# A change to a kernel

A Trainium2 kernel in Tile. Each change is traced through the code before it is run; then its result is given, and at the end why.

## The inputs

From the reference program:

~~~python
D_MODEL = 1024
BATCH = 1
SEQ = 1024
DEPTH = 2
DEC_BATCH = 1
DEC_SEQ = 32
PAST_LEN = 256
CHUNK = 64
Q_BLOCK = 128
PLE_DIM = 256
D_FF = 4 * D_MODEL
MLA_HEADS = 8
MLA_NOPE = 64
MLA_ROPE = 32
MLA_V = 64
MLA_Q_LORA = 384
MLA_KV_LORA = 256
MLA_SCALE = (MLA_NOPE + MLA_ROPE) ** -0.5
RET_HEADS = 8
RET_DK = 32
RET_DV = 64
D_MIX = MLA_HEADS * MLA_V + RET_HEADS * RET_DV
ROPE_THETA = 10000.0
EPS = 1e-6
NEG = -1e30
IN_SPLITS = (MLA_Q_LORA, MLA_KV_LORA, MLA_ROPE, RET_HEADS * RET_DK, RET_HEADS * RET_DK,
             RET_HEADS * RET_DV, RET_HEADS * RET_DV)
D_IN = sum(IN_SPLITS)
kernel_name = "hybrid_mla_retention_streaming_step"
_drawn_inputs = setup_inputs
def setup_inputs(seed: int = 0) -> dict:
    key = jax.random.key(seed)
    ks = jax.random.split(key, 24)
    f32 = jnp.float32
    def nrm(k, shape, scale=1.0):
        return jax.random.normal(k, shape, f32) * scale
    def gain(k, shape):
        return 1.0 + 0.05 * jax.random.normal(k, shape, f32)
    return {
        'x_prompt': nrm(ks[0], (BATCH, SEQ, D_MODEL)),
        'x_sample': nrm(ks[1], (DEC_BATCH, DEC_SEQ, D_MODEL)),
        'cache_ckv': nrm(ks[2], (DEPTH, DEC_BATCH, PAST_LEN, MLA_KV_LORA)),
        'cache_krope': nrm(ks[3], (DEPTH, DEC_BATCH, PAST_LEN, MLA_ROPE)),
        'state_ret': nrm(ks[4], (DEPTH, DEC_BATCH, RET_HEADS, RET_DK, RET_DV)),
        'p_prompt': nrm(ks[5], (DEPTH, BATCH, SEQ, PLE_DIM)),
        'p_sample': nrm(ks[6], (DEPTH, DEC_BATCH, DEC_SEQ, PLE_DIM)),
        'norm_mix_w': gain(ks[7], (DEPTH, D_MODEL)),
        'w_in': nrm(ks[8], (DEPTH, D_MODEL, D_IN), D_MODEL ** -0.5),
        'q_norm_w': gain(ks[9], (DEPTH, MLA_Q_LORA)),
        'w_uq': nrm(ks[10], (DEPTH, MLA_Q_LORA, MLA_HEADS * (MLA_NOPE + MLA_ROPE)), MLA_Q_LORA ** -0.5),
        'kv_norm_w': gain(ks[11], (DEPTH, MLA_KV_LORA)),
        'w_ukv': nrm(ks[12], (DEPTH, MLA_KV_LORA, MLA_HEADS * (MLA_NOPE + MLA_V)), MLA_KV_LORA ** -0.5),
        'ret_gn_w': gain(ks[13], (DEPTH, RET_HEADS * RET_DV)),
        'w_out': nrm(ks[14], (DEPTH, D_MIX, D_MODEL), D_MIX ** -0.5),
        'norm_ffn_w': gain(ks[15], (DEPTH, D_MODEL)),
        'w_ff1': nrm(ks[16], (DEPTH, D_MODEL, D_FF), D_MODEL ** -0.5),
        'w_ff2': nrm(ks[17], (DEPTH, D_FF, D_MODEL), D_FF ** -0.5),
        'norm_ple_w': gain(ks[18], (DEPTH, D_MODEL)),
        'w_ple_gate': nrm(ks[19], (DEPTH, D_MODEL, D_MODEL), D_MODEL ** -0.5),
        'w_ple_proj': nrm(ks[20], (DEPTH, PLE_DIM, D_MODEL), PLE_DIM ** -0.5),
        'final_norm_w': gain(ks[21], (D_MODEL,)),
    }
def setup_inputs(seed=0):
    import zlib
    import numpy as np
    out = dict(_drawn_inputs(seed))
    spreads = {}
    factors = {'q_norm_w': 8.0, 'norm_ple_w': 7.07}
    for name, (base, spread) in spreads.items():
        noise = np.random.default_rng([zlib.crc32(name.encode()), seed]).standard_normal(out[name].shape)
        drawn = base * np.exp(spread * noise) if base else spread * noise
        out[name] = __import__('jax').numpy.asarray(drawn.astype(out[name].dtype))
    for name, factor in factors.items():
        out[name] = (out[name] * factor).astype(out[name].dtype)
    return out
~~~

## The kernel

This version passes the check below. Parts that the changes do not touch are left out, as marked.

~~~python
import heapq
import math
from contextlib import ExitStack
import numpy as np
import concourse.bass as bass
import concourse.tile as tile
from concourse import mybir
from concourse._compat import with_exitstack
from concourse.masks import make_identity
F16 = mybir.dt.float16
F32 = mybir.dt.float32
AF = mybir.ActivationFunctionType
ALU = mybir.AluOpType
AX = mybir.AxisListType
P = 128
D = 1024
SEQ = 1024
DSEQ = 32
PAST = 256
NTOK = SEQ + DSEQ
DEPTH = 2
KT = D // P
QL = 384
KVL = 256
RP = 32
NH = 8
NOPE = 64
DV = 64
RDK = 32
EPS = 1e-6
PLE = 256
DFF = 4096
SA = 32.0
SW = 64.0
UN = 1.0 / (SA * SW)
SQ = 2.0
SK = 8.0
SV = 16.0
SP = math.log(1024.0)
SCALE = (NOPE + RP) ** -0.5
ESC = SCALE / (SQ * SK)
RQ = 4.0
RK = 8.0
RO = RQ * RK * SV
SST = RK * SV
WARM = 44
TILES = [(i * P, P) for i in range(SEQ // P)] + [(SEQ, DSEQ)]
GROUPS = [(0, 384), (384, 384), (768, 288)]
HALF = NTOK // 2
PG = [(i * 176, 176) for i in range(3)]
PW = [(i * 264, 264) for i in range(2)]
PROD = {1: 0, 2: 1, 3: 6, 4: 2, 5: 3, 6: 4, 7: 5}
C_COS, C_SIN, C_DEC, C_G128, C_GIN, C_GP, C_GS, C_MASK, C_N = 0, 288, 576, 592, 594, 596, 598, 600, 728
H_BLK, H_A, H_B, H_N = 0, 512, 640, 704
V_MIX, V_FFN, V_PLE, V_GN, V_L = 0, 8, 16, 24, 28
V_FIN = DEPTH * V_L
V_N = V_FIN + 8
U_Q, U_KV, U_UQ, U_RET, U_UKV, U_OUT, U_FF1, U_FF2, U_GATE, U_PROJ = 0, 8, 16, 22, 46, 50, 66, 130, 194, 210
U_L = 214
class Model:
    COST = {"dve": (0.07, 1 / 960), "act": (0.13, 1 / 1350), "pool": (0.1, 1 / 480)}
    LAG = {"dve": 0.17, "act": 0.16, "pool": 0.08, "pe": 0.24}
    def __init__(self):
        self.free = {"dve": 0.0, "act": 0.0, "pool": 0.0, "pe": 0.0, "dma": 0.0}
        self.write = {}
        self.read = {}
        self.used = {}
        self.pool = {}
    def new(self, tag, bufs, tile):
        ago = self.pool.setdefault(tag, [])
        ts = sorted((self.used.get(n, 0.0) for n in ago), reverse=True)
        if len(ts) >= bufs:
            self.read[tile.name] = {(0, 1 << 30): (ts[bufs - 1], "")}
        ago.append(tile.name)
        del ago[:-4 * bufs]
        return tile
# ... lines 77 to 92 left out
    def late(table, ap, eng):
        d = table.get(ap.name)
        if not d:
            return 0.0
        t = 0.0
        for lo, hi in Model.spans(ap):
            for (a, b), (x, by) in d.items():
                if x > t and by != eng and a <= hi and lo <= b:
                    t = x
        return t
    def ready(self, eng, ins, outs=()):
        t = 0.0
        for ap in ins:
            t = max(t, self.late(self.write, ap, eng))
        for ap in outs:
            t = max(t, self.late(self.write, ap, eng), self.late(self.read, ap, eng))
        return t
    def run(self, eng, ins, outs, cost, lag=None, start=0.0):
        t = max(start, self.free[eng], self.ready(eng, ins, outs))
        self.free[eng] = e = t + cost
        lag = self.LAG[eng] if lag is None else lag
        for table, aps in ((self.read, ins), (self.write, outs)):
            for ap in aps:
                d = table.setdefault(ap.name, {})
                for sp in self.spans(ap):
                    if sp not in d or d[sp][0] <= e + lag:
                        d[sp] = (e + lag, eng)
                self.used[ap.name] = max(e + lag, self.used.get(ap.name, 0.0))
        return e
class Op:
    def __init__(self, engine, name, args, kw, lead=0.3):
        self.engine, self.name, self.args, self.kw, self.lead = engine, name, args, kw, lead
    def when(self):
        ins, outs, _ = self.engine.parts(self.args, self.kw)
        m = self.engine.model
        return max(m.ready(self.engine.kind, ins, outs), m.free[self.engine.kind]) - self.lead
    def emit(self):
        getattr(self.engine, self.name)(*self.args, **self.kw)
class Need:
    def __init__(self, model, *aps, lead=0.0):
        self.model, self.aps, self.lead = model, aps, lead
    def when(self):
        return self.model.ready("pe", self.aps) - self.lead
    def emit(self):
        pass
class Engine:
    def __init__(self, engine, kind, model, keep, ordered):
        self.engine, self.kind, self.model, self.keep, self.ordered = engine, kind, model, keep, ordered
        self.q = Lazy(self)
    @staticmethod
    def parts(args, kw):
        aps = [a for a in args if isinstance(a, bass.AP)]
        out = kw["out"] if "out" in kw else aps.pop(0)
        ins = aps + [a for k, a in kw.items() if k not in ("out", "accum_out") and isinstance(a, bass.AP)]
        outs = [out] + ([kw["accum_out"]] if "accum_out" in kw else [])
        return ins, outs, max(a.free_size() if callable(a.free_size) else a.free_size for a in ins + [out])
    def __getattr__(self, name):
        f = getattr(self.engine, name)
        def emit(*args, **kw):
            ins, outs, n = self.parts([a.ap() if not isinstance(a, bass.AP) and hasattr(a, "mls") else a for a in args], kw)
            c0, c1 = Model.COST[self.kind]
            self.model.run(self.kind, ins, outs, c0 + n * c1)
            x = f(*args, **kw)
            if self.ordered[0]:
                self.keep(x)
            return x
        return emit
class Lazy:
    def __init__(self, engine):
        self.engine = engine
    def __getattr__(self, name):
        return lambda *args, lead=0.3, **kw: Op(self.engine, name, args, kw, lead)
class Pipe:
    def __init__(self):
        self.now = 0.0
        self.n = 0
        self.q = []
    def push(self, t, gen, op):
        heapq.heappush(self.q, (t, self.n, gen, op))
        self.n += 1
    def spawn(self, gen, delay=0.0):
        self.push(self.now + delay, gen, None)
    def _step(self):
        t, _, gen, op = heapq.heappop(self.q)
        self.now = now = max(self.now, t)
        while True:
            if callable(op):
                if not op():
# ... lines 181 to 195 left out
    def poll(self):
        while self.q and self.q[0][0] <= self.now:
            self._step()
    def wait(self, done):
        t = self.now
        while not done():
            self._step()
            if self.now - t > 500:
                raise RuntimeError("no progress")
    def drain(self):
        while self.q:
            self._step()
    def later(self, *steps):
        def run():
            for x in steps:
                if callable(x):
                    x()
                else:
                    yield x
        self.spawn(run())
@with_exitstack
def kernel_body(ctx, tc, xT, pT, wts, vecs, qnw, kvnw, cf, ch, cckT, ckrT, st_in,
                       yT, ckv_p, kr_p, st_p, ckv_s, kr_s, st_s):
    nc = tc.nc
    cpool = ctx.enter_context(tc.tile_pool(name="cpool", bufs=1))
    arena = ctx.enter_context(tc.tile_pool(name="arena", bufs=24))
    wpool = ctx.enter_context(tc.tile_pool(name="wpool", bufs=14))
    spool = ctx.enter_context(tc.tile_pool(name="spool", bufs=2))
    tpool = ctx.enter_context(tc.tile_pool(name="tpool", bufs=12))
    ppool = ctx.enter_context(tc.tile_pool(name="ppool", bufs=2))
    mpool = ctx.enter_context(tc.tile_pool(name="mpool", bufs=8))
    ps_mm = ctx.enter_context(tc.tile_pool(name="ps_mm", bufs=2, space=bass.MemoryType.PSUM))
    ps_mx = ctx.enter_context(tc.tile_pool(name="ps_mx", bufs=2, space=bass.MemoryType.PSUM))
    ps_st = ctx.enter_context(tc.tile_pool(name="ps_st", bufs=2, space=bass.MemoryType.PSUM))
    ps_o = ctx.enter_context(tc.tile_pool(name="ps_o", bufs=2, space=bass.MemoryType.PSUM))
    pipe = Pipe()
    model = Model()
    def bank(kind):
        pool = {"mm": ps_mm, "mx": ps_mx, "st": ps_st, "o": ps_o}[kind]
        return model.new(kind, 2, pool.tile([P, 512], F32, tag=kind, name=kind))
    def slot(name):
        return arena.tile([P, 2, NTOK], F16, tag="a", name=name)
    def T(name="t"):
        return model.new("t", 12, tpool.tile([P, HALF], F32, tag="t", name=name))
    live = [0]
    def hold(n):
        live[0] += n
    def room(n):
        return live[0] + n <= 11
    def U2(name="u"):
        u = T(name)
        return u[:, 0:256], u[:, 256:512]
    def PT(name="p"):
        return model.new("t", 12, tpool.tile([P, 2, 512], F16, tag="t", name=name))
    def M(name="m"):
        return mpool.tile([P, 16], F32, tag="m", name=name)
# ... lines 252 to 255 left out
    def dma(out, in_):
        model.run("dma", [in_], [out], in_.nbytes() / 180e3 + 0.05, 2.0, pipe.now)
        nc.sync.dma_start(out=out, in_=in_)
    def pe(out, ins, cost):
        pipe.now = model.run("pe", ins, [out], cost)
    def mm(out, lhsT, rhs, start, stop, skip=False):
        keep(nc.tensor.matmul(out, lhsT, rhs, start=start, stop=stop, skip_group_check=skip))
        n = 1
        for d in rhs.shape[1:]:
            n *= d
        pe(out, (lhsT, rhs), max(25.0, (4 if rhs.dtype == F32 else 1) * n / 2.4 + 2.5) / 1000.0)
    def tr(out, in_, ident):
        keep(nc.tensor.transpose(out, in_, ident))
        pe(out, (in_, ident), 0.11)
    h = cpool.tile([P, KT, NTOK], F32, name="h")
    vec = cpool.tile([P, V_N], F32, name="vec")
    c = cpool.tile([P, C_N], F32, name="c")
    c16 = cpool.tile([P, H_N], F16, name="c16")
    wfirst = []
    for g0, gn in [(0, P), (P, P), (2 * P, 384), (640, 416)]:
# ... lines 276 to 279 left out
        if g0 == P:
            for k in range(KT):
                if k % 2 == 0:
                    stage = arena.tile([P, 2, 528], F32, tag="a", name="stage")
# ... lines 284 to 287 left out
    id32 = cpool.tile([P, P], F32, name="id32")
    make_identity(nc, id32)
    id16 = cpool.tile([P, P], F16, name="id16")
    dve.tensor_copy(id16, id32)
    ones = cpool.tile([P, P], F32, name="ones")
    dve.memset(ones, 1.0)
    pw = cpool.tile([P, 8], F32, name="pw")
    dve.memset(pw, -0.5)
    cosT = c[:, C_COS:C_COS + 288].rearrange("p (t d) -> p t d", t=9)
    sinT = c[:, C_SIN:C_SIN + 288].rearrange("p (t d) -> p t d", t=9)
    mask = c[:, C_MASK:C_MASK + P]
    blk = c16[:, H_BLK:H_BLK + 512].rearrange("p (h n) -> p h n", h=4)
    am = c16[:, H_A:H_A + P]
    bm = c16[:, H_B:H_B + 64]
    def vcol(i):
        return vec[:, i:i + 1]
    def split_a(hi, lo, src, scale):
        act.activation(hi, src, AF.Copy, scale=scale)
        dve.scalar_tensor_tensor(lo, src, scale, hi, op0=ALU.mult, op1=ALU.subtract)
    wcount = [0]
    def load_unit(layer, u, n=512, s=None, w=None):
        if s is None:
            s = spool.tile([P, 512], F32, tag="s", name="s")
            dma(out=s[:, :n], in_=wts[layer, u, :, 0:n])
        if w is None:
            w = wpool.tile([P, 2, 512], F16, tag="w", name="w")
        wcount[0] += 1
        if wcount[0] % 3 == 0:
            dve.tensor_scalar(w[:, 0, :n], s[:, :n], SW, None, op0=ALU.mult)
        else:
            act.activation(w[:, 0, :n], s[:, :n], AF.Copy, scale=SW)
        dve.scalar_tensor_tensor(w[:, 1, :n], s[:, :n], SW, w[:, 0, :n],
                                       op0=ALU.mult, op1=ALU.subtract)
        return w
    def three(ps, pairs, start=True, stop=True, poll=False):
        n = len(pairs)
        for i, (ah, al, bh, bl) in enumerate(pairs):
            mm(ps, ah, bh, start=(start and i == 0), stop=False)
            mm(ps, ah, bl, start=False, stop=False)
            mm(ps, al, bh, start=False, stop=(stop and i == n - 1))
            if poll and i < n - 1:
                pipe.poll()
    def rstd_small(dst, src, n, eps, rows):
        pool.tensor_scalar(src[:rows, :n], src[:rows, :n], eps, None, op0=ALU.add)
        pool.tensor_tensor(dst[:rows, :n], src[:rows, :n], pw[:rows, :n], op=ALU.pow)
    def norm_first(t, xs):
        t0, tn = TILES[t]
        sq = [T("sq0"), T("sq1")]
        sv = [a[:, :512].rearrange("p (k n) -> p k n", k=4)[:, :, :tn] for a in sq]
        for i in range(2):
            act.activation(sv[i], h[:, 4 * i:4 * i + 4, t0:t0 + tn], AF.Square)
        yield
        ps = bank("mx")
        for k in range(KT):
            mm(ps[:tn, 0:1], sq[k // 4][:, (k % 4) * P:(k % 4) * P + tn], ones[:, 0:1], start=(k == 0), stop=(k == 7))
        rs = M("rs")
        dve.tensor_scalar(rs[:tn, 0:1], ps[:tn, 0:1], 1.0 / D, EPS, op0=ALU.mult, op1=ALU.add)
        pool.tensor_tensor(rs[:tn, 1:2], rs[:tn, 0:1], pw[:tn, 0:1], op=ALU.pow)
        diag = T("diag")
        dve.tensor_scalar(diag[:tn, :tn], id32[:tn, :tn], rs[:tn, 1:2], SA, op0=ALU.mult, op1=ALU.mult)
        yield
        pb = bank("mx")
        mm(pb[:, :tn], ones[:tn, :], diag[:tn, :tn], start=True, stop=True)
        ys = [T("y0"), T("y1")]
        for k in range(KT):
            y = ys[k // 4][:, (k % 4) * P:(k % 4) * P + tn]
            dve.scalar_tensor_tensor(y, h[:, k, t0:t0 + tn], vcol(V_MIX + k), pb[:, :tn],
                                           op0=ALU.mult, op1=ALU.mult)
            hi = xs[k][:, 0, t0:t0 + tn]
            act.activation(hi, y, AF.Copy, scale=1.0)
            pool.tensor_tensor(xs[k][:, 1, t0:t0 + tn], y, hi, op=ALU.subtract)
        yield
    def halves(a):
        return a.rearrange("p (s t) -> p s t", s=2)
    def norm_chain(g, wbase, done, xs=None, ops=None, final=None, fin=None):
        a, w = PG[g]
        n = 2 * w
        yield lambda: room(4)
        hold(4)
        acc = [T("acc0"), T("acc1")]
        left = [2]
        def squares(z):
            ac = acc[z]
            for k in range(z, KT, 2):
                yield lambda: fin is None or k in fin
                hv = halves(h[:, k])[:, :, a:a + w]
                if k < 2:
                    yield act.q.activation(halves(ac[:, :n]), hv, AF.Square)
                else:
                    sq = T("sq")
                    yield act.q.activation(halves(sq[:, :n]), hv, AF.Square)
                    yield dve.q.tensor_tensor(ac[:, :n], ac[:, :n], sq[:, :n], op=ALU.add)
            left[0] -= 1
        for z in range(2):
            pipe.spawn(squares(z))
        yield lambda: left[0] == 0
        hold(-2)
        yield Need(model, acc[0][:, :n], acc[1][:, :n])
        tl = [(o, min(P, n - o)) for o in range(0, n, P)]
        nt = len(tl)
        ps = bank("mx")
        rs = M("rs")
        pool.memset(rs, 1.0)
        for j, (o, tn) in enumerate(tl):
            mm(ps[:tn, j:j + 1], acc[0][:, o:o + tn], ones[:, 0:1], start=True, stop=False)
            mm(ps[:tn, j:j + 1], acc[1][:, o:o + tn], ones[:, 0:1], start=False, stop=True)
        hold(-2)
        lr = tl[-1][1]
        yield dve.q.tensor_scalar(rs[:, :nt - 1], ps[:, :nt - 1], 1.0 / D, EPS, op0=ALU.mult, op1=ALU.add)
        yield dve.q.tensor_scalar(rs[:lr, nt - 1:nt], ps[:lr, nt - 1:nt], 1.0 / D, EPS, op0=ALU.mult, op1=ALU.add)
        yield pool.q.tensor_tensor(rs[:, 4:4 + nt], rs[:, :nt], pw[:, :nt], op=ALU.pow)
        yield lambda: room(2)
        hold(2)
        diag = T("diag")
        for j, (o, tn) in enumerate(tl):
            yield dve.q.tensor_scalar(diag[:tn, o:o + tn], id32[:tn, :tn], rs[:tn, 4 + j:5 + j],
                                      1.0 if final is not None else SA, op0=ALU.mult, op1=ALU.mult)
        yield Need(model, diag[:, :n])
        pb = bank("mx")
        for j, (o, tn) in enumerate(tl):
            mm(pb[:, o:o + tn], ones[:tn, :], diag[:tn, o:o + tn], start=True, stop=True)
        rb = T("rb")
        act.activation(rb[:, :n], pb[:, :n], AF.Copy, scale=1.0)
        hold(-1)
        hv = lambda k: halves(h[:, k])[:, :, a:a + w]
        rbv = halves(rb[:, :n])
        left = [KT if ops is None else KT // 2]
        def one(k):
            y = T("y")
            yield dve.q.scalar_tensor_tensor(halves(y[:, :n]), hv(k), vcol(wbase + k), rbv, op0=ALU.mult, op1=ALU.mult)
            if final is not None:
                dma(out=halves(final[k * P:(k + 1) * P])[:, :, a:a + w], in_=halves(y[:, :n]))
            else:
                hi, lo = (halves(xs[k][:, i])[:, :, a:a + w] for i in range(2))
                yield act.q.activation(hi, halves(y[:, :n]), AF.Copy, scale=1.0)
                yield (dve if k % 2 else pool).q.tensor_tensor(lo, halves(y[:, :n]), hi, op=ALU.subtract)
            hold(-1)
            left[0] -= 1
        def four(k):
            R1, R2, R3 = T("r1"), T("r2"), T("r3")
            for kk, r in ((k, R1), (k + 4, R2)):
                yield dve.q.scalar_tensor_tensor(halves(r[:, :n]), hv(kk), vcol(wbase + kk), rbv, op0=ALU.mult, op1=ALU.mult)
            y11, y21, s3, y12, y22, s1 = (r[:, i * w:i * w + w] for r in (R1, R2) for i in range(3))
            s2, s4 = R3[:, :w], R3[:, w:2 * w]
            yield dve.q.tensor_tensor(s1, y21, y22, op=ALU.add)
            yield dve.q.tensor_tensor(s3, y11, y21, op=ALU.subtract)
            parts = [4]
            def split(*args):
                yield from split_ops(ops[k], *args)
                parts[0] -= 1
            pipe.spawn(split((0, 5), R1.rearrange("p (o t) -> p o t", o=3)[:, ::2], a, w, pool))
            yield pool.q.tensor_tensor(s2, s1, y11, op=ALU.subtract)
            pipe.spawn(split((3,), s1, a, w, dve))
            yield pool.q.tensor_tensor(s4, y12, s2, op=ALU.subtract)
            pipe.spawn(split((4, 6), halves(R3[:, :n]), a, w, dve))
            pipe.spawn(split((1, 2), halves(R2[:, :n]), a, w, pool))
            yield lambda: parts[0] == 0
            hold(-3)
            left[0] -= 1
        for k in range(left[0]):
            need = 1 if ops is None else 3
            yield lambda: room(need)
            hold(need)
            pipe.spawn(one(k) if ops is None else four(k))
        yield lambda: left[0] == 0
        hold(-1)
        done.add(g)
    def split_ops(op, which, src, a, w, eng):
        if len(which) == 2:
            sl = op["p"][which]
            hi, lo = sl[:, 0, :, a:a + w], sl[:, 1, :, a:a + w]
        else:
            sl = op["o"][which[0]]
            hi, lo = sl[:, 0, a:a + w], sl[:, 1, a:a + w]
        yield act.q.activation(hi, src, AF.Copy, scale=1.0)
        yield eng.q.tensor_tensor(lo, src, hi, op=ALU.subtract)
        for o in which:
            op["n"][o].update(range(a // 88, (a + w) // 88))
    PAIRS_X = ((0, 5), (1, 2), (4, 6), (3,))
    PAIRS_R = ((0, 1), (2, 3), (4, 5), (6,))
    def operands(name, nk, pairs):
        out, single = [], None
        for k in range(nk):
            op = {"p": {}, "o": {}, "n": [set() for _ in range(7)]}
            for pr in pairs:
                if len(pr) == 2 or k % 2 == 0:
                    sl = slot(f"{name}{k}{pr[0]}").rearrange("p a (o t) -> p a o t", o=2)
                if len(pr) == 2:
                    op["p"][pr] = sl
                    op["o"][pr[0]], op["o"][pr[1]] = sl[:, :, 0], sl[:, :, 1]
                else:
                    single = sl if k % 2 == 0 else single
                    op["o"][pr[0]] = single[:, :, k % 2]
            out.append(op)
        return out
    def stage(layer, u):
        b11 = spool.tile([P, 512], F32, tag="s", name="s")
        dma(out=b11, in_=wts[layer, u])
        st2 = arena.tile([P, 2, HALF], F32, tag="a", name="stage")
        dma(out=st2[:, :, :512], in_=wts[layer, u + 2:u + 4].rearrange("u p n -> p u n"))
        b21 = spool.tile([P, 512], F32, tag="s", name="s")
        dma(out=b21, in_=wts[layer, u + 1])
        return b11, b21, st2[:, 0, :512], st2[:, 1, :512]
    wlive = [0]
    def put(W, i, src):
        yield lambda: wlive[0] < 14
        wlive[0] += 1
        w = wpool.tile([P, 2, 512], F16, tag="w", name="w")
        yield act.q.activation(w[:, 0], src, AF.Copy, scale=SW, lead=0.1)
        yield dve.q.scalar_tensor_tensor(w[:, 1], src, SW, w[:, 0], op0=ALU.mult, op1=ALU.subtract, lead=0.1)
        W[i] = w
    def load_group(W, staged, gap, after):
        b11, b21, b12, b22 = staged
        yield lambda: room(2)
        hold(2)
        t1, t2 = T("t1")[:, :512], T("t2")[:, :512]
        def ops():
            yield pool.q.tensor_tensor(t1, b12, b11, op=ALU.subtract)
            yield pool.q.tensor_tensor(t2, b22, t1, op=ALU.subtract)
            yield lambda: 2 in W
            yield pool.q.tensor_tensor(b21, b21, t2, op=ALU.subtract)
            yield pool.q.tensor_tensor(b12, b22, b12, op=ALU.subtract)
            W["t"] = True
        pipe.spawn(ops())
        for i, src in ((1, b11), (2, b21), (5, t1), (6, t2), (3, b22), (7, b12), (4, b21)):
            if i in (7, 4):
                yield lambda: "t" in W
            yield from put(W, i, src)
            yield 0.0
        hold(-2)
        after()
    def ready(i, W, X, a, w):
        cols = set(range(a // 88, (a + w) // 88))
        return i in W and all(cols <= x["n"][PROD[i]] for x in X)
    def prod(ps, i, W, o, X, a, w, start):
        n = len(X)
        pipe.wait(lambda: ready(i, W, X, a, w))
        for k in range(n):
            wh, wl = (W[i][:, z, o + k * P:o + k * P + P] for z in range(2))
            xh, xl = (X[k]["o"][PROD[i]][:, z, a:a + w] for z in range(2))
            mm(ps[:, :w], wh, xh, start=start and k == 0, stop=False, skip=not start)
            mm(ps[:, :w], wh, xl, start=False, stop=False, skip=not start)
            mm(ps[:, :w], wl, xh, start=False, stop=k == n - 1, skip=not start)
            if k < n - 1:
                pipe.poll()
    tail = [None]
    def flush():
        f, tail[0] = tail[0], None
        if f:
            f()
    def arrive(W, X, a, w):
        if not ready(1, W, X, a, w):
            flush()
        pipe.wait(lambda: ready(1, W, X, a, w))
    acnt = [0]
    def abank():
        acnt[0] += 1
        return bank("o" if acnt[0] % 2 else "st")
    def stt(out, a, s, b, op0=ALU.mult, op1=ALU.add, eng=None):
        (eng or dve).scalar_tensor_tensor(out, a, s, b, op0=op0, op1=op1)
    def unit_c(W, X, a, w, A, t1, c12, c22, c21, f11, fm, f22, f12, f21, free=0):
        E, F = bank("mm"), bank("mx")
        prod(A, 1, W, 0, X, a, w, True)
        act.activation(t1, A[:, :w], AF.Copy, scale=UN)
        pipe.poll()
        flush()
        prod(E, 6, W, 0, X, a, w, True)
        stt(c12, E[:, :w], UN, t1)
        pipe.poll()
        prod(F, 5, W, 0, X, a, w, True)
        stt(c22, F[:, :w], UN, t1)
        pipe.poll()
        prod(A, 2, W, 0, X, a, w, False)
        f11(A)
        fm()
        pipe.poll()
        prod(E, 7, W, 0, X, a, w, False)
        stt(c22, E[:, :w], UN, c22)
        f22()
        pipe.poll()
        prod(F, 3, W, 0, X, a, w, False)
        stt(c12, F[:, :w], UN, c12)
        f12()
        def last():
            prod(E, 4, W, 0, X, a, w, False)
            stt(c21, E[:, :w], UN, t1)
            f21()
            wlive[0] -= free
            pipe.poll()
        tail[0] = last
        pipe.poll()
    def ff1_unit(W, X, a, w, op, free):
        arrive(W, X, a, w)
        pipe.wait(lambda: room(4))
        hold(4)
        R = [T("r1"), T("r2"), T("r3"), T("r4")]
        R1, R2, R3, R4 = R
        def sq(x):
            stt(x, x, 0.0, x, op0=ALU.max, op1=ALU.mult)
        def f11(A):
            act.activation(R1[:, :w], A[:, :w], AF.Relu, scale=UN)
        parts = [4]
        def split(*args):
            yield from split_ops(op, *args)
            parts[0] -= 1
            if parts[0] == 0:
                hold(-4)
        def f22():
            pipe.later(act.q.activation(R2[:, :w], R2[:, :w], AF.Relu), act.q.activation(R2[:, :w], R2[:, :w], AF.Square))
        def f12():
            def rest():
                yield dve.q.scalar_tensor_tensor(R1[:, :2 * w], R1[:, :2 * w], 0.0, R1[:, :2 * w], op0=ALU.max, op1=ALU.mult)
                yield from split((0, 1), halves(R1[:, :2 * w]), a, w, pool)
            pipe.spawn(rest())
        def f21():
            sq(R4[:, w:2 * w])
            def rest():
                yield pool.q.tensor_tensor(R2[:, w:2 * w], R4[:, w:2 * w], R2[:, :w], op=ALU.add)
                pipe.spawn(split((2, 3), halves(R2[:, :2 * w]), a, w, dve))
                yield pool.q.tensor_tensor(R3[:, w:2 * w], R1[:, :w], R4[:, w:2 * w], op=ALU.subtract)
                yield pool.q.tensor_tensor(R3[:, :w], R2[:, w:2 * w], R1[:, :w], op=ALU.subtract)
                pipe.spawn(split((4, 5), halves(R3[:, :2 * w]), a, w, dve))
                yield pool.q.tensor_tensor(R4[:, :w], R1[:, w:2 * w], R3[:, :w], op=ALU.subtract)
                yield from split((6,), R4[:, :w], a, w, dve)
            pipe.spawn(rest())
        unit_c(W, X, a, w, abank(), R3[:, :w], R1[:, w:2 * w], R2[:, :w], R4[:, w:2 * w], f11, lambda: None, f22, f12, f21, free)
    def ff2_unit(W, X, a, w, m0):
        acnt[0] += 1
        kind = "o" if acnt[0] % 2 else "st"
        A = [bank(kind) for _ in range(2)]
        E = [bank("mm") for _ in range(2)]
        hq = lambda r, n, hf: h[:, m0 + r + 2 * n, hf * HALF + a:hf * HALF + a + w]
        sc = 1.0 / SW
        def add(r, n, hf, ps):
            stt(hq(r, n, hf), ps[:, :w], sc, hq(r, n, hf))
        def side(r, n, hf, ps, t):
            act.activation(t, ps[:, :w], AF.Copy, scale=sc)
            def finish():
                yield pool.q.tensor_tensor(hq(r, n, hf), hq(r, n, hf), t, op=ALU.add)
                if r == 1:
                    hold(-1)
            pipe.spawn(finish())
        for i in (1, 7, 2, 6, 4, 3, 5):
            if i in (2, 3):
                pipe.wait(lambda: room(1))
                hold(1)
                t = T("t")
            for r in range(2):
                ps = A[r] if i in (1, 6, 5) else E[r] if i in (7, 4) else bank("mx")
                prod(ps, i, W, 2 * r * P, X, a, w, i in (1, 7, 2, 3))
                if i == 1:
                    add(r, 0, 0, ps)
                elif i == 7:
                    add(r, 1, 1, ps)
                elif i == 2:
                    side(r, 0, 0, ps, t[:, r * w:r * w + w])
                elif i == 6 or i == 4:
                    add(r, 0, 1, ps)
                elif i == 3:
                    side(r, 1, 0, ps, t[:, r * w:r * w + w])
                else:
                    add(r, 1, 0, ps)
                    add(r, 1, 1, ps)
                pipe.poll()
            if i == 1:
                flush()
    def need(done, g):
        pipe.wait(lambda: g in done)
    def fm_group(ps, wsl, xs, g, nk, order=None):
        g0, gn = GROUPS[g]
        three(ps[:, :gn], [wsl(k) + (xs[k][:, 0, g0:g0 + gn], xs[k][:, 1, g0:g0 + gn])
                           for k in (order or range(nk))])
    def wfm(units):
        def f(k):
            w = units[k // 4]
            o = (k % 4) * P
            return w[:, 0, o:o + P], w[:, 1, o:o + P]
        return f
    rot = [0]
    def any_bank():
        rot[0] = (rot[0] + 1) % 4
        return bank(("mm", "mx", "st", "o")[rot[0]])
    kr_c = cpool.tile([P, 2, PAST], F16, name="kr_c")
    sbar = cpool.tile([P, 2, 64], F32, name="sbar")
    sb16 = cpool.tile([P, 2, 2, 64], F16, name="sb16")
    ck_c = cpool.tile([P, 2, 2, PAST], F16, name="ck_c")
    xs = [slot(f"x{k}") for k in range(KT)]
    xdone = set()
    nf = [norm_first(t, xs) for t in range(len(TILES))]
    warm = bank("mm")
    wsrc = cpool.tile([P, P], F16, name="wsrc")
    dve.memset(wsrc, 0.0)
    for _ in range(WARM):
        mm(warm[:, 0:P], wsrc, wsrc, start=True, stop=True)
    for t in (0, 0, 0, 1, 1):
        next(nf[t])
    for L in range(DEPTH):
        vb = L * V_L
        nwt = arena.tile([P, 2, QL], F32, tag="a", name="nwt")
        nwt, nwt_ = nwt[:, 0], nwt[:, 1, :KVL]
        dma(out=nwt, in_=qnw[L:L + 1, :].to_broadcast([P, QL]))
        ql = [slot(f"ql{k}") for k in range(3)]
        wu = [load_unit(L, U_Q + k, QL, wfirst[k] if L == 0 else None) for k in range(KT)]
        wkv = []
        def ql_chain(t, t0, tn, ps, ql=ql):
            s = M("s")
            junk = T("junk")
            act.activation(junk[:tn, :QL], ps[:tn, :QL], AF.Square, scale=QL ** -0.5, accum_out=s[:tn, 0:1])
            r = M("r")
            rstd_small(r, s, 1, EPS / (UN * UN), tn)
            qn = T("qn")
            dve.scalar_tensor_tensor(qn[:tn, :QL], ps[:tn, :QL], r[:tn, 0:1], nwt[:tn], op0=ALU.mult, op1=ALU.mult)
            yield 2.5
            pt = bank("mx")
            for k in range(3):
                tr(pt[:, k * P:k * P + tn], qn[:tn, k * P:(k + 1) * P], id32[:tn, :tn])
            for k in range(3):
                split_a(ql[k][:, 0, t0:t0 + tn], ql[k][:, 1, t0:t0 + tn], pt[:, k * P:k * P + tn], SA)
        order = range(9) if L == 0 else (0, 1, 5, 2, 3, 4, 6, 7, 8)
        for n, t in enumerate(order):
            t0, tn = TILES[t]
            if L > 0:
                need(xdone, 0 if n < 1 else 1 if n < 3 else 2)
            else:
                if t + 2 < 9:
                    next(nf[t + 2])
            ps = bank("mm")
            prs = [(xs[k][:, 0, t0:t0 + tn], xs[k][:, 1, t0:t0 + tn], wu[k][:, 0, :QL], wu[k][:, 1, :QL])
                   for k in range(KT)]
# ... lines 717 to 734 left out
        def kv_chain(t, t0, tn, ps, ck=ck, krn=krn, L=L):
            s = M("s")
            junk = T("junk")
            act.activation(junk[:tn, :KVL], ps[:tn, :KVL], AF.Square, scale=KVL ** -0.5, accum_out=s[:tn, 0:1])
            r = M("r")
            rstd_small(r, s, 1, EPS / (UN * UN), tn)
            cn = T("cn")
            kr = cn[:tn, 288:320]
            act.activation(kr, ps[:tn, KVL:288], AF.Copy, scale=UN)
            a1, a2 = cn[:tn, 320:352], cn[:tn, 352:384]
            dve.tensor_tensor(a1, kr, cosT[:tn, t, :], op=ALU.mult)
# ... lines 746 to 771 left out
        s = spool.tile([P, 512], F32, tag="s", name="s")
        dma(out=s.rearrange("p (k t) -> p k t", k=2), in_=cckT[L].rearrange("(k p) t -> p k t", p=P))
        split_a(ck_c[:, 0], ck_c[:, 1], s.rearrange("p (k t) -> p k t", k=2), SA)
        s = spool.tile([P, 512], F32, tag="s", name="s")
# ... lines 776 to 780 left out
        Q = [[slot(f"q{p}{i}") for i in range(2)] for p in range(4)]
        wu = [load_unit(L, U_UQ + i, 384) for i in range(6)]
        def q_chain(t, t0, tn, hf, ps, Q=Q):
            qs = T("qs")
            act.activation(qs[:tn, :384], ps[:tn, :384], AF.Copy, scale=UN * SQ)
            qv = qs[:tn, :384].rearrange("p (h d) -> p h d", h=4)
            qr = qv[:, :, 64:96]
# ... lines 788 to 799 left out
            for i in range(2):
                qp = Q[2 * hf + i]
                src = pt[:96, i * 256:(i + 1) * 256].rearrange("p (h n) -> p h n", h=2)[:, :, :tn]
                split_a(qp[0][:96, :, t0:t0 + tn], qp[1][:96, :, t0:t0 + tn], src, 1.0)
        for t, (t0, tn) in enumerate(TILES):
            for hf in range(2):
# ... lines 806 to 811 left out
        def ret_step(hf, t, t0, tn, ps, wvg, mrh, L=L, vb=vb):
            r1, r2 = U2("r12")
            qk = T("qk")[:, 0:256]
            v8 = lambda a: a.rearrange("p (h d) -> p h d", h=8)
            v82 = lambda a: a.rearrange("p (h s d) -> p h s d", h=8, s=2)
            dve.tensor_tensor(v8(r1[:tn]), v8(ps[:tn, :256]),
                                    cosT[:tn, t:t + 1, :].to_broadcast([tn, 8, RP]), op=ALU.mult)
# ... lines 819 to 825 left out
            kt = ppool.tile([P, 2, 128], F16, tag="kt", name="kt", bufs=3)
            dve.tensor_copy(kt[:tn, 0], qk[:tn, 128:256])
            dve.tensor_tensor(kt[:tn, 1], qk[:tn, 128:256], kt[:tn, 0], op=ALU.subtract)
            vt = ppool.tile([P, 2, 256], F16, tag="vt", name="vt", bufs=2)
            th, sil = U2("sil")
# ... lines 831 to 834 left out
            fq = ppool.tile([P, 2, 2, 128], F16, tag="fq", name="fq", bufs=2)
            src = pt[:, 0:256].rearrange("p (a n) -> p a n", a=2)[:, :, :tn]
            split_a(fq[:, 0, :, :tn], fq[:, 1, :, :tn], src, 1.0)
            qb = PT("qb")
            qb4 = qb.rearrange("p a (h n) -> p a h n", h=4)
# ... lines 840 to 851 left out
            sh4 = sh.rearrange("p a (h n) -> p a h n", h=4)
            act.activation(sh4[:tn, 0, :, :tn], sf4[:tn, :, :tn], AF.Copy, scale=1.0)
            pool.tensor_tensor(sh4[:tn, 1, :, :tn], sf4[:tn, :, :tn], sh4[:tn, 0, :, :tn], op=ALU.subtract)
            yield 3.5
            if t == 8:
                dma(out=sbar[:, hf, :], in_=st_in[L, hf * P:(hf + 1) * P, :])
                dve.tensor_scalar(sbar[:, hf, :], sbar[:, hf, :], c[:, C_GIN + hf:C_GIN + hf + 1], None, op0=ALU.mult)
                dve.tensor_copy(sb16[:, hf, 0], sbar[:, hf, :])
                dve.tensor_tensor(sb16[:, hf, 1], sbar[:, hf, :], sb16[:, hf, 0], op=ALU.subtract)
                yield 3.5
            po = bank("o")
# ... lines 863 to 877 left out
            if t >= 7:
                so = ppool.tile([P, 64], F32, tag="so", name="so")
# ... lines 880 to 884 left out
            else:
                dve.tensor_scalar(sbar[:, hf, :], sbar[:, hf, :], c[:, C_G128 + hf:C_G128 + hf + 1], None, op0=ALU.mult)
                dve.tensor_copy(sb16[:, hf, 0], sbar[:, hf, :])
                dve.tensor_tensor(sb16[:, hf, 1], sbar[:, hf, :], sb16[:, hf, 0], op=ALU.subtract)
            v4 = lambda a: a.rearrange("p (h d) -> p h d", h=4)
            mu = M("mu")
            dve.tensor_reduce(mu[:tn, 0:4], v4(po[:tn, :256]), axis=AX.X, op=ALU.add)
            dve.tensor_scalar(mu[:tn, 0:4], mu[:tn, 0:4], 1.0 / DV, None, op0=ALU.mult)
            cen, sq = U2("cen")
            dve.tensor_tensor(v4(cen[:tn]), v4(po[:tn, :256]),
                                    mu[:tn, 0:4].unsqueeze(2).to_broadcast([tn, 4, DV]), op=ALU.subtract)
            act.activation(sq[:tn], cen[:tn], AF.Square, scale=DV ** -0.5)
            dve.tensor_reduce(mu[:tn, 4:8], v4(sq[:tn]), axis=AX.X, op=ALU.add)
            r = M("r")
# ... lines 899 to 908 left out
            for j in range(2):
                f = 2 * hf + j
                y = ys[j]
                act.activation(y[:, :tn], pt[:, j * P:j * P + tn], AF.Copy, scale=vcol(vb + V_GN + f))
                split_a(mrh[j][:, 0, t0:t0 + tn], mrh[j][:, 1, t0:t0 + tn], y[:, :tn], 0.5 * UN * SA)
        def first(gen):
            d, v = next(gen)
            def rest():
                yield d
                yield from gen
            r = rest()
            next(r)
            return d, v, r
        for hf in range(2):
# ... lines 923 to 927 left out
            for t, (t0, tn) in enumerate(TILES):
# ... lines 929 to 937 left out
                split_a(vt[:tn, 0], vt[:tn, 1], pv[:tn, 0:256], SV * UN)
                act.activation(th[:tn], pv[:tn, 256:512], AF.Tanh, scale=0.5 * UN)
                dve.scalar_tensor_tensor(sil[:tn], th[:tn], 1.0, pv[:tn, 256:512], op0=ALU.add, op1=ALU.mult)
                pipe.poll()
        def kv_proj(p, st, L=L, ck=ck, krn=krn):
# ... lines 943 to 946 left out
            VK = [slot(f"v{p}{i}") for i in range(2)]
# ... lines 948 to 965 left out
            for b in (range(0, 4), range(4, 8), range(8, 9), range(9, 11)):
# ... lines 967 to 978 left out
                nb = len(b)
                src = ps[:rows, :nb * P].rearrange("p (t h d) -> p t h d", t=nb, h=2)
                split_a(Vv[0][:rows, b[0]:b[0] + nb, :, 0:64], Vv[1][:rows, b[0]:b[0] + nb, :, 0:64], src, SV * UN)
                yield
        def max_pass(p, i, st, Q=Q):
# ... lines 984 to 986 left out
            for qt in range(8):
                q0 = qt * P
                nk = (qt + 1) * P
                for c0 in range(0, nk, 512):
                    cn_ = min(512, nk - c0)
                    px = bank("mx")
                    last = c0 + cn_ == nk
                    mm(px[:, :cn_], Qh[0:96, q0:q0 + P], Kh[0:96, c0:c0 + cn_], start=True, stop=not last)
                    if last:
                        mm(px[:, cn_ - 64:cn_], am, bm, start=False, stop=True)
                    col = qt if c0 == 0 else 5 + qt
                    dve.reduce_max(mt[:, col:col + 1], px[:, :cn_], axis=AX.X)
                    yield
            px = bank("mx")
            mm(px[:DSEQ, 0:PAST], Qh[0:96, SEQ:NTOK], Kc[0][0:96, i], start=True, stop=True)
            mm(px[:DSEQ, PAST:PAST + DSEQ], Qh[0:96, SEQ:NTOK], Kh[0:96, SEQ:NTOK], start=True, stop=True)
            dve.reduce_max(mt[:DSEQ, 8:9], px[:DSEQ, :PAST + DSEQ], axis=AX.X)
            m16 = ppool.tile([P, 16], F16, tag="m16", name="m16", bufs=2)
# ... lines 1005 to 1008 left out
            for b in range(3):
                pr = bank("mx")
                n = 0
                for qt in range(4 * b, min(4 * b + 4, 9)):
                    rows = TILES[qt][1]
                    mm(pr[0:1, n:n + rows], m16[:rows, qt:qt + 1], id16[:rows, :rows], start=True, stop=True)
                    n += rows
                act.activation(Qh[96:97, b * 512:b * 512 + n], pr[0:1, :n], AF.Copy, scale=1.0)
                yield
        ma = [None] * 4
# ... lines 1019 to 1021 left out
        def s_tile(p, i, j, b):
# ... lines 1023 to 1029 left out
            for kb, qs0, qn_, o in segs:
                k0 = kb * P
                mm(pst[:, o:o + qn_], Kh[0:97, k0:k0 + P], Qh[0:97, qs0:qs0 + qn_], start=True, stop=False)
                mm(pst[:, o:o + qn_], Kh[0:96, k0:k0 + P], Ql[0:96, qs0:qs0 + qn_], start=False, stop=False)
                mm(pst[:, o:o + qn_], Kl[0:96, k0:k0 + P], Qh[0:96, qs0:qs0 + qn_], start=False, stop=True)
            n = 384 if diag else 512
            e = T("e")
            act.activation(e[:, :n], pst[:, :n], AF.Exp, scale=ESC)
            if diag:
                pool.memset(e[64:128, 0:64], 0.0)
                pool.memset(e[64:128, 256:320], 0.0)
            pp = PT("pp")
            dve.tensor_copy(pp[:, 0, :n], e[:, :n])
            pool.tensor_tensor(pp[:, 1, :n], e[:, :n], pp[:, 0, :n], op=ALU.subtract)
            return pp
        obank = {}
# ... lines 1046 to 1073 left out
        def o_chain(p, j, o):
            if ma[p] is None:
                ma[p] = slot(f"ma{p}")
            q0 = j * 256
            pt = bank("mm")
            for qq in range(2):
                tr(pt[:, qq * P:(qq + 1) * P], o[:, qq * P:(qq + 1) * P], id32)
            split_a(ma[p][:, 0, q0:q0 + 256], ma[p][:, 1, q0:q0 + 256], pt[:, 0:256], SA / SV)
            yield 0.0
        def sample_chain(p, i):
# ... lines 1084 to 1087 left out
            for kb in range(3):
# ... lines 1089 to 1095 left out
                o = kb * DSEQ
                mm(pst[:kn_, o:o + DSEQ], kh_[0:97], Qh[0:97, SEQ:NTOK], start=True, stop=False)
                mm(pst[:kn_, o:o + DSEQ], kh_[0:96], Ql[0:96, SEQ:NTOK], start=False, stop=False)
                mm(pst[:kn_, o:o + DSEQ], kl_[0:96], Qh[0:96, SEQ:NTOK], start=False, stop=True)
            e = T("e")
            act.activation(e[:, 0:64], pst[:, 0:64], AF.Exp, scale=ESC)
            act.activation(e[:DSEQ, 64:96], pst[:DSEQ, 64:96], AF.Exp, scale=ESC)
            pp = PT("pp")
            dve.tensor_copy(pp[:, 0, 0:64], e[:, 0:64])
            dve.tensor_copy(pp[:DSEQ, 0, 64:96], e[:DSEQ, 64:96])
            dve.tensor_tensor(pp[:, 1, 0:64], e[:, 0:64], pp[:, 0, 0:64], op=ALU.subtract)
            dve.tensor_tensor(pp[:DSEQ, 1, 64:96], e[:DSEQ, 64:96], pp[:DSEQ, 0, 64:96], op=ALU.subtract)
            yield 2.0
            po = bank("mm")
# ... lines 1110 to 1130 left out
        def chunk(gen):
            next(gen, None)
            pipe.poll()
        def run_all(gen):
            for _ in gen:
                pipe.poll()
        def out_part(ps, w, src, m, g):
            g0, gn = GROUPS[g]
            fm_group(ps, lambda k: (w[:, 0, k * P:(k + 1) * P], w[:, 1, k * P:(k + 1) * P]), src, g, 4)
            hh = h[:, m, g0:g0 + gn]
            dve.scalar_tensor_tensor(hh, ps[:, :gn], UN, hh, op0=ALU.mult, op1=ALU.add)
        def out_ret(L=L):
            un = {}
            for g, m in [(0, m) for m in range(8)] + [(g, m) for m in range(8) for g in (1, 2)]:
                if m not in un:
                    un[m] = load_unit(L, U_OUT + 2 * m + 1)
                out_part(bank("mm"), un[m], mr, m, g)
                yield
# ... lines 1149 to 1187 left out
        W = [{} for _ in us]
# ... lines 1189 to 1196 left out
        pipe.drain()
        ordered[0] = True
        x2 = operands("x2", KT // 2, PAIRS_X)
        x2done = set()
        wlive[0] = 6
        def load(n, gap=2.1, delay=0.0):
            def after():
                if n + 1 < len(us):
                    staged[n + 1] = stage(L, us[n + 1])
            if n < len(us):
                def wait():
                    yield delay
                    yield lambda: n in staged
                    yield from load_group(W[n], staged[n], gap, after)
                pipe.spawn(wait())
# ... lines 1212 to 1228 left out
        def load_gate(wg, L=L):
            def fetch(u):
                t = spool.tile([P, 512], F32, tag="s", name="s")
                dma(out=t, in_=wts[L, u])
                return t
# ... lines 1234 to 1240 left out
            for n, (m, i, u) in enumerate(seq):
                src = nxt.pop(0)
                if i == "p":
                    while not room(1) or (m > 2 and m - 4 not in pjdone):
                        yield 0.3
                    hold(1)
                    w = PT("up")
                    act.activation(w[:, 0], src, AF.Copy, scale=SW)
                    yield 0.7
                    stt(w[:, 1], src, SW, w[:, 0], op1=ALU.subtract)
                    wg[m]["p"] = wg[m + 1]["p"] = w
                    yield 0.7
                else:
                    yield from put(wg[m], i, src)
                if n + 2 < len(seq):
                    nxt.append(fetch(seq[n + 2][2]))
        pjdone = set()
        def gate_unit(wm, x3, pp, m, g):
            a, w = PG[g]
            n = 2 * w
            pipe.wait(lambda: all(i in wm for i in ("p", 0, 1)))
            pj, ps = any_bank(), any_bank()
            xv = lambda x, i: halves(x[:, i])[:, :, a:a + w]
            three(halves(pj[:, :n]), [tuple(wm["p"][:, i, (2 * k + m % 2) * P:(2 * k + m % 2 + 1) * P] for i in range(2)) +
                                      tuple(xv(pp[k], i) for i in range(2)) for k in range(2)])
            t = T("pj")
            act.activation(t[:, :n], pj[:, :n], AF.Copy, scale=0.5 * UN)
            if g == 2 and m % 2:
                hold(-1)
                pjdone.add(m - 1)
            pipe.poll()
            three(halves(ps[:, :n]), [tuple(wm[k // 4][:, i, (k % 4) * P:(k % 4 + 1) * P] for i in range(2)) +
                                      tuple(xv(x3[k], i) for i in range(2)) for k in range(KT)], poll=True)
            th = T("th")
            act.activation(th[:, :n], ps[:, :n], AF.Tanh, scale=0.5 * UN)
            hold(2)
            def fin():
                yield dve.q.scalar_tensor_tensor(t[:, :n], th[:, :n], 1.0, t[:, :n], op0=ALU.add, op1=ALU.mult)
                hh = halves(h[:, m])[:, :, a:a + w]
                yield (pool if m % 2 else dve).q.tensor_tensor(hh, halves(t[:, :n]), hh, op=ALU.add)
                hold(-2)
                hdone[g].add(m)
            pipe.spawn(fin())
        x3done = set()
        for e in range(8):
# ... lines 1286 to 1295 left out
            if e == 4:
                pp = [slot(f"pp{k}") for k in range(2)]
                def load_pp(pp=pp, L=L):
                    for k in range(2):
                        for g0, gn in GROUPS:
# ... lines 1301 to 1306 left out
                            hi, lo = (pp[k][:, i, g0:g0 + gn] for i in range(2))
                            act.activation(hi, s[:, :gn], AF.Copy, scale=SA)
                            yield 0.6
                            stt(lo, s[:, :gn], SA, hi, op1=ALU.subtract)
                            hold(-1)
                pipe.spawn(load_pp())
# ... lines 1313 to 1346 left out
_INS = ["xT", "pT", "wts", "vecs", "qnw", "kvnw", "cf", "ch", "cckT", "ckrT", "st_in"]
_OUTS = [((D, NTOK), "float32"), ((DEPTH, SEQ, KVL), "float32"), ((DEPTH, SEQ, RP), "float32"),
# ... lines 1349 to 1378 left out
def _units(i):
    f = np.float32
    L = DEPTH
# ... lines 1382 to 1395 left out
    def fm(a):
        K, N = a.shape[1:]
        return a.reshape(L, K // 512, 4, P, N // P, P).transpose(0, 4, 1, 3, 2, 5).reshape(L, -1, P, 512)
# ... lines 1399 to 1426 left out
def kernel(**inputs):
# ... lines 1428 to 1432 left out
    for name in _INS:
        a = lay[name]
        arrays[f"in_{name}_dram"] = a
        args.append(nc.dram_tensor(f"in_{name}_dram", a.shape, mybir.dt.from_np(a.dtype), kind="ExternalInput").ap())
    for i, (shape, dtype) in enumerate(_OUTS):
        args.append(nc.dram_tensor(f"out_{i}_dram", shape, mybir.dt.from_np(np.dtype(dtype)), kind="ExternalOutput").ap())
# ... lines 1439 to 1446 left out
~~~

## The check

Each version is built for the chip and then run in the instruction-level simulator with its race detector on. The run must end, and the outputs must be finite and agree with the reference within bounds. A version can fail by a data race, a semaphore race, a deadlock, NaN or inf, wrong values, a read of memory that it has not written, or a refusal by the build. The simulator fills memory that was never written with NaN and refuses most reads of bytes that still belong to an earlier tile. Tile gives a tile its slot at its first write; tiles of one tag take their slots in the order in which the code first writes them, while other ready work may be reordered; a deadlock over slots is found when the kernel is built.

## Change 1, to the kernel above

~~~diff
--- before.py
+++ after.py
@@ -493,8 +493,8 @@
         yield lambda: wlive[0] < 14
         wlive[0] += 1
         w = wpool.tile([P, 2, 512], F16, tag="w", name="w")
-        yield act.q.activation(w[:, 0], src, AF.Copy, scale=SW, lead=0.1)
-        yield dve.q.scalar_tensor_tensor(w[:, 1], src, SW, w[:, 0], op0=ALU.mult, op1=ALU.subtract, lead=0.1)
+        yield act.q.activation(w[:, 0], src, AF.Copy, scale=SW, lead=0.3)
+        yield dve.q.scalar_tensor_tensor(w[:, 1], src, SW, w[:, 0], op0=ALU.mult, op1=ALU.subtract, lead=0.3)
         W[i] = w
     def load_group(W, staged, gap, after):
         b11, b21, b12, b22 = staged
~~~

### Trace

1. The diff has one hunk, in `put`.
- The `act.q.activation(w[:, 0], src, ...)` line: `lead` goes from 0.1 to 0.3. It writes the hi half of a `wpool` tile, tag "w", [128, 2, 512] F16, bufs=14.
- The `dve.q.scalar_tensor_tensor(w[:, 1], ...)` line: the same. It reads `src` (tags "s", "a", "t") and `w[:, 0]`, and writes the lo half.
- No shape, index, PSUM bank or semaphore is edited.

2. Does `lead` reach an instruction? `Lazy` takes it as `lambda *args, lead=0.3, **kw: Op(...)`, and `emit` passes only `*self.args, **self.kw`. Its one use is `when`: `max(m.ready(...), m.free[...]) - self.lead`. Operands and engines are identical. The ops become due 0.2 model units earlier, which alters their emission position among other generators' ops. The comparison in `_step` (181 to 195) and the body of `keep` (252 to 255) are left out.

3. Can the reader of `w[:, 0]` be emitted before its writer? Both yields sit in one generator, activation first, and `W[i] = w` follows the second. `prod` begins with `pipe.wait(lambda: ready(i, W, X, a, w))`, which needs `i in W`; `gate_unit` waits on `all(i in wm for i in ("p", 0, 1))`. These gates test flags, not times, so the matmuls are traced after both halves and Tile derives its waits from that order.

4. Can `b21` be overwritten before put 2 reads it? Running `load_group`: the order is 1 (b11), 2 (b21), 5 (t1), 6 (t2), 3 (b22), 7 (b12), 4 (b21). `ops` has `yield lambda: 2 in W` ahead of `tensor_tensor(b21, b21, t2)`, so both reads of put 2 are traced first. Puts 7 and 4 stand behind `yield lambda: "t" in W`, set after both in-place updates. Closed by those two lines.

5. Can put 5 or put 6 read `t1` or `t2` before Pool's write is traced? No flag stands directly in front of them, so this needs the sequence.
- `pipe.spawn(ops())` queues at `self.now`, ahead of put 1's yields.
- The `t1` op reads `b12` and `b11`; put 1 reads `b11`. The `t1` op is the first op of `ops`, and the `t2` op is the second.
- Between the spawn and put 5 the main generator emits four ops on two engines, with `yield 0.0` after each put. The DVE op of each put becomes due only at the modelled end of its activation: cost 0.13 + 512/1350 = 0.51, plus lag 0.16, minus lead.
- With lead 0.1 that is 0.57 after the activation starts; with 0.3 it is 0.37. Two puts shrink the margin by up to 0.8 over four ops.

6. What holds the Pool ops back? `when` uses `m.free["pool"] - 0.3` and the arrival of `b12` and `b22`. `stage` issues `b11`, then `st2`, then `b21`, and `dma` serialises on `free["dma"]`. A 256 KiB unit costs 262144/180e3 + 0.05 = 1.51, plus lag 2.0. So `st2` is modelled ready 1.51 before `b21`, and put 2 needs `b21`. On the DMA side the `t1` op is due before put 2 in both versions.
- On the Pool side a 512-column op costs 0.1 + 512/480 = 1.17. The `t2` op is due at about the end of the `t1` op minus 0.3, since `late` skips entries with `by != eng` false and `free` decides.
- With staged data already present at time T and Pool free: `t1` is emitted at T, `t2` is due at T + 0.87. Put 5 cannot be due before `t1`'s modelled write, T + 1.17 + 0.08 − 0.3 = T + 0.95, which is later than T + 0.87. Put 6 then follows the `t2` emission.
- If Pool's modelled backlog exceeds the time of puts 1 and 2, put 5 could be traced before `t1` is written, since `late` returns 0.0 for a name without an entry. The printed lines allow this but do not show that it occurs; the window widens only by fractions of a unit.

7. Slots. Tag "w" is gated by `yield lambda: wlive[0] < 14`, equal to bufs=14, and released by counters such as `wlive[0] -= free` after the last `prod`. Tag "t" is gated by `room` at 11 against 12 bufs; `hold(-2)` comes after put 4. Neither count depends on `lead`. Earlier emission moves the activation ahead of other ACT and DVE work, but its slot's earlier readers are traced before the counter drops.

8. Values. The split arithmetic is unchanged. Reordering may swap additions into `h`, a rounding-level effect.

9. Weighing. No fault is certain. The riskiest access is put 5 and put 6 reading `t1` and `t2`, which would be a read of unwritten bytes under a long Pool backlog; `pipe.spawn(ops())` ahead of two full puts, and the arithmetic of step 6, cover the ordinary case. A slot deadlock from the new order ranks second, held off by `wlive[0] < 14`. The forecast is a pass.

Verdict before the run: it passes the check (chance of passing: 85 in 100).

### Result

The version read memory that it had not written, or went out of bounds.

~~~text
RuntimeError: Attempt to read data for sbuf tensor t1_9400 (id: 962) accessed memory that's potentially conflicting with
  - pp_8494 (line 249, id: 836)
  - rb_9250 (line 239, id: 931)
~~~

## Trying a fix

Step 6, last point, found it: put 5's activation reads t1_9400 before Pool's first write is emitted, so its bytes still belong to pp_8494 and rb_9250. The new leads let this happen. A flag must order t1 and t2; ff1_unit's readers of R1 and R2 need one too.

~~~diff
--- before.py
+++ after.py
@@ -502,7 +502,10 @@
         hold(2)
         t1, t2 = T("t1")[:, :512], T("t2")[:, :512]
+        made = set()
         def ops():
             yield pool.q.tensor_tensor(t1, b12, b11, op=ALU.subtract)
+            made.add(5)
             yield pool.q.tensor_tensor(t2, b22, t1, op=ALU.subtract)
+            made.add(6)
             yield lambda: 2 in W
             yield pool.q.tensor_tensor(b21, b21, t2, op=ALU.subtract)
@@ -511,4 +514,6 @@
         pipe.spawn(ops())
         for i, src in ((1, b11), (2, b21), (5, t1), (6, t2), (3, b22), (7, b12), (4, b21)):
+            if i in (5, 6):
+                yield lambda: i in made
             if i in (7, 4):
                 yield lambda: "t" in W
@@ -583,4 +588,5 @@
         R = [T("r1"), T("r2"), T("r3"), T("r4")]
         R1, R2, R3, R4 = R
+        pre = set()
         def sq(x):
             stt(x, x, 0.0, x, op0=ALU.max, op1=ALU.mult)
@@ -594,8 +600,10 @@
                 hold(-4)
         def f22():
-            pipe.later(act.q.activation(R2[:, :w], R2[:, :w], AF.Relu), act.q.activation(R2[:, :w], R2[:, :w], AF.Square))
+            pipe.later(act.q.activation(R2[:, :w], R2[:, :w], AF.Relu), act.q.activation(R2[:, :w], R2[:, :w], AF.Square),
+                       lambda: pre.add(2))
         def f12():
             def rest():
                 yield dve.q.scalar_tensor_tensor(R1[:, :2 * w], R1[:, :2 * w], 0.0, R1[:, :2 * w], op0=ALU.max, op1=ALU.mult)
+                pre.add(1)
                 yield from split((0, 1), halves(R1[:, :2 * w]), a, w, pool)
             pipe.spawn(rest())
@@ -603,4 +611,5 @@
             sq(R4[:, w:2 * w])
             def rest():
+                yield lambda: len(pre) == 2
                 yield pool.q.tensor_tensor(R2[:, w:2 * w], R4[:, w:2 * w], R2[:, :w], op=ALU.add)
                 pipe.spawn(split((2, 3), halves(R2[:, :2 * w]), a, w, dve))
~~~

Puts 5 and 6 now start only after the Pool write of their source is emitted, whatever the backlog. The Pool ops before those flags wait on no put, so no cycle arises, and no slot count changes. The added waits in ff1_unit rest on ops already queued. The remaining risk is a slot deadlock or another misordering at a left-out line under the new emission order. Chance of passing: 84 in 100.

The patched version passed the check.

The run confirms that the gated order of `t1` and `t2` passes with `lead=0.3` kept; the patched version was not run on a chip. The patch cures the fault. It gives up emitting put 5, and the puts queued behind it, ahead of a late Pool write. The `pre` gates in `ff1_unit` close an order that only the modelled times kept, but no message showed that fault and no run tested those hunks alone.

## Why change 1 failed

Tile can derive a wait of a read on a write only when the write is traced before the read. The kernel's timing model does not secure that order, since `late` returns 0.0 for a tile with no entry. Before the change only timing protected the read: in `when`, `lead=0.1` made it due 0.2 later than `lead=0.3` does.

By the code, a chip would be harmed too: stale bytes would be split into `W[5]` and used as weights.

The trace in hindsight. Steps 5 and 6 reached the fault, and step 9 discounted it. Step 6 said "The printed lines allow this but do not show that it occurs", and step 9 said the arithmetic covers "the ordinary case". That arithmetic assumed "Pool free" and `t1` emitted at T. Pool also carries splits and adds for `norm_chain`, `ff1_unit` and `ff2_unit`.

Step 6 also missed a second delay. `Model.new` sets `self.read[tile.name]` to a slot-release time, which `ready` applies to the write of `t1` but not to its read. No line closed the suspicion, so it should have lowered the forecast. The actual timeline rests partly on `_step`, which is left out.

Step 5's "up to 0.8" is likely overstated. Engine ops call `model.run` without `start`, so leads do not add up: the direct shift is 0.2.

The second suspicion, a slot deadlock, did not occur. The patched version keeps the same `wlive` and `room` gates.

To carry over. When a change shifts emission times in a kernel whose generators are interleaved by a timing model, list each tile written in one generator and read in another. Where neither a flag nor the order of the code puts the read after the write, as a `pipe.spawn` of the reader after the write does, count it as an open suspicion, since idle-engine arithmetic does not close it.
